# A change to a kernel

A Trainium2 kernel in raw Bass. Each change is traced through the code before it is run; then its result is given, and at the end why.

## The inputs

From the reference program:

~~~python
D_MODEL = 1024
BATCH = 1
SEQ = 512
DEPTH = 1
MIX_WIDTH = D_MODEL
ATT_WIDTH = MIX_WIDTH // 2
RWKV_WIDTH = MIX_WIDTH - ATT_WIDTH
HD_ATT = 64
H_ATT = ATT_WIDTH // HD_ATT
HD_RWKV = 64
H_RWKV = RWKV_WIDTH // HD_RWKV
Q_LORA = 256
KV_LATENT = 128
IDX_HEADS = 8
IDX_DIM = 64
TOPK_MAX = 256
Q_BLOCK = 128
NUM_BUCKETS = 32
MAX_DISTANCE = 128
DECAY_LORA = 64
AAA_LORA = 64
GATE_LORA = 160
GN_EPS = 64e-5
ATT_COLS = Q_LORA + KV_LATENT + IDX_DIM + IDX_HEADS
RWKV_COLS = 3 * RWKV_WIDTH + DECAY_LORA + AAA_LORA + GATE_LORA
IN_COLS = ATT_COLS + RWKV_COLS
D_FF = -(-8 * D_MODEL // 768) * 256
NORM_EPS = 1e-6
DEPTH_2 = 2
CHUNK = 64
RMS_EPS = 1e-6
D_FF_2 = 2816
POOL_WINDOWS = (2, 4, 8, 16)
POOL_GROUP = D_MODEL // 8
POOL_WIDTH = POOL_GROUP * len(POOL_WINDOWS)
FOX_HEADS = 8
FOX_HEAD_DIM = D_MODEL // (2 * FOX_HEADS)
FOX_WIDTH = FOX_HEADS * FOX_HEAD_DIM
AB_IN = POOL_WIDTH + 3 * FOX_WIDTH + FOX_HEADS
AB_MIX = POOL_WIDTH + FOX_WIDTH
MLA_HEADS = 16
MLA_V = 64
def setup_inputs(seed=0):
    out = dict(first_inputs(seed))
    for name, value in second_inputs(seed + 1).items():
        if name != "x":
            out[name + "_2"] = value
    return out
def setup_inputs(seed=0):
    import zlib
    import numpy as np
    out = dict(_drawn_inputs(seed))
    spreads = {}
    factors = {'mix_post_norm': 2.98,
     'ffn_post_norm': 3.696,
     'q_norm': 4.289,
     'kv_norm': 4.446,
     'idx_k_norm': 4.831,
     'w_decay_up': 8.0,
     'a0': 3.581,
     'k_k': 8.0,
     'k_a': 3.007,
     'ln_x_gain': 4.314,
     'ln_x_bias': 8.0,
     'mla_q_norm_2': 8.0,
     'mla_kv_norm_2': 8.0}
    for name, (base, spread) in spreads.items():
        noise = np.random.default_rng([zlib.crc32(name.encode()), seed]).standard_normal(out[name].shape)
        drawn = base * np.exp(spread * noise) if base else spread * noise
        out[name] = __import__('jax').numpy.asarray(drawn.astype(out[name].dtype))
    for name, factor in factors.items():
        out[name] = (out[name] * factor).astype(out[name].dtype)
    return out
~~~

## The kernel

This version passes the check below. Parts that the changes do not touch are left out, as marked.

~~~python
import math
from collections import namedtuple
from contextlib import ExitStack
import numpy as np
import concourse.bass as bass
from concourse import mybir
F32 = mybir.dt.float32
F32R = mybir.dt.float32r
I32 = mybir.dt.int32
ALU = mybir.AluOpType
ACT = mybir.ActivationFunctionType
AX = mybir.AxisListType
P = 128
T = 512
D = 1024
KD = D // P
F = 2816
KF = F // P
HD = 64
TB = T // P
# ... lines 21 to 46 left out
    at, out = base, {}
# ... lines 48 to 64 left out
    def add(self, name, count, src, marks=2, split=True, frees=None, halves=False):
# ... lines 66 to 74 left out
        self.slots, self.before, self.parts, self.count, self.half = [], [], [], [], []
# ... lines 76 to 108 left out
class Core:
# ... lines 110 to 117 left out
        self.x_squares, self.post_inv, self.next_inv, self.last_pair = (self.coef[:, a:b] for a, b in ((56, 60), (40, 44), (44, 48), (48, 50)))
# ... lines 119 to 124 left out
        self.banks = ctx.enter_context(nc.psum_tensor("bank", [P, 8, 512], F32))
        self.bank = [self.banks[:, i, :] for i in range(8)]
# ... lines 127 to 135 left out
    def k(self, name):
        a, b = CONST[name]
        return self.const[:, a:b]
    def p(self, name, i=0):
        return self.par[:, COL[name] + i:COL[name] + i + 1]
    def keep_clock(self, pe, bank, n):
        for _ in range(n):
            pe.matmul(bank[:, 0:P], self.k("ident"), self.k("ident"), start=True, stop=True)
# ... lines 144 to 160 left out
    def load(self, sp, n):
        at = 0
        for piece in self.plan.parts[n]:
            place, src = piece if isinstance(piece, tuple) else (None, piece)
# ... lines 165 to 170 left out
        self.K, self.src, self.dst, self.bank = K, src, dst, bank
# ... lines 172 to 184 left out
        K, d = self.K, self.dst
# ... lines 186 to 193 left out
        K = self.K
        K.nc.scalar.activation(K.warm[:, :], K.k("eps")[:, 0:1], ACT.Sqrt)
class Rstd:
    def __init__(self, K, st, tag, bank, out, width, sums=None):
        self.K, self.bank, self.out, self.width, self.sums = K, bank, out, width, sums
        self.col = st.sb(f"{tag}_root", [P, TB])
        self.value = K.bank[out][:, :]
        self.s_root, self.s_inv, self.s_out = st.sems(f"{tag}_root", f"{tag}_inverse", f"{tag}_spread")
    def root(self, act):
        K = self.K
        if self.sums:
            act.wait_ge(self.sums.s_sum, 1)
        K.nc.scalar.activation(self.col[:, :], K.bank[self.bank][:, 0:TB], ACT.Sqrt, bias=K.k("eps")[:, 0:1],
                               scale=1.0 / self.width).then_inc(self.s_root, 1)
# ... lines 208 to 211 left out
        K = self.K
# ... lines 213 to 221 left out
    def __init__(self, K, st, gain, exact=False):
        self.K, self.gain, self.exact = K, gain, exact
        self.s_sq, self.s_hh, self.s_lo, self.s_acc = st.sems("next_squared", "next_high", "next_low", "next_squares_added")
    def scalar(self, k):
        K = self.K
# ... lines 227 to 231 left out
        K = self.K
# ... lines 233 to 237 left out
        K = self.K
# ... lines 239 to 245 left out
class PostNorm:
    def __init__(self, K, st, coef, acc, sq):
        self.K, self.coef, self.acc, self.sq, self.col = K, coef, acc, sq, st.sb("post_col", [P, TB])
        self.s_sq, self.s_sum, self.s_root, self.s_inv, self.s_spread, self.s_x = st.sems(
            "post_squared", "post_summed", "post_root", "post_inverse", "post_spread", "x")
    def squares(self, act, prev):
        K = self.K
        act.wait_ge(prev.s_acc, 1)
        for m in range(2):
            act.wait_ge(prev.done[0], prev.done[1] - 1 + m)
            K.nc.scalar.activation(self.sq[m], K.h[:, KD - 2 + m, :], ACT.Square).then_inc(self.s_sq, 1)
    def sums(self, pe, prev):
        K = self.K
        pe.wait_ge(prev.s_acc, 1)
        pe.wait_ge(prev.done[0], prev.done[1] - 2)
        for m, x in enumerate([self.acc] + list(self.sq)):
            if m:
                if m == 1:
# ... lines 264 to 270 stand in the diff
        for b in range(TB):
            last = pe.matmul(K.bank[5][:, b * P:(b + 1) * P], self.col[:, b:b + 1].broadcast_to([P, P]), K.k("ident"), start=True, stop=True)
        last.then_inc(self.s_spread, 1)
# ... lines 274 to 280 stand in the diff
    def scale(self, dve, k):
        K = self.K
# ... lines 283 to 287 left out
        K = self.K
        K.nc.vector.tensor_tensor(K.x[:, k, :], K.bank[4 + 2 * (k % 2)][:, :], K.x[:, k, :], ALU.add).then_inc(self.s_x, 1)
class MixSums:
    def __init__(self, K, st, coef, room):
        self.K, self.coef = K, coef
        self.acc, self.sq, self.scaled, self.cross = room[0:3], room[3:5], room[5:7], room[7:9]
        self.s_h, self.s_sq, self.s_cross, self.s_acc, self.s_pair, self.s_own, self.s_sum, self.s_root = st.sems(
            "h", "squared", "crossed", "added", "pair", "own_sums", "sums", "root")
    def scalar(self, n, bank):
        K, act = self.K, self.K.nc.scalar
# ... lines 298 to 301 left out
        if n < KD - 1:
            act.activation(self.scaled[n % 2] if n else self.acc[1], bank, ACT.Square, scale=self.coef(n)).then_inc(self.s_sq, 1)
# ... lines 304 to 306 left out
        K = self.K
# ... lines 308 to 312 left out
    def pair(self, dve):
        K, c = self.K, self.coef(KD - 1)
        K.nc.vector.memset(K.last_pair[:, 0:1], 1.0)
        K.nc.vector.tensor_tensor(K.last_pair[:, 1:2], c, c, ALU.mult).then_inc(self.s_pair, 1)
    def add(self, pool):
# ... lines 318 to 321 left out
        for n in range(1, KD - 1):
            pool.wait_ge(self.s_sq, n + 1)
            p.tensor_tensor(self.acc[0], self.acc[0], self.sq[n % 2], ALU.add)
            p.tensor_tensor(self.acc[1], self.acc[1], self.scaled[n % 2], ALU.add)
            pool.wait_ge(self.s_cross, n + 1)
# ... lines 327 to 353 stand in the diff
class MixNorm:
    def __init__(self, K, st, coef, gain, shift):
        self.K, self.coef, self.gain, self.shift = K, coef, gain, shift
        self.s_u, self.s_root, self.s_inv, self.s_post, self.s_norm, self.s_h = st.sems(
            "new_squares", "root", "inverse", "post_spread", "norm_spread", "normed")
    def spread(self, pe):
        K = self.K
        for col, bank, s, first in ((K.post_inv, 5, self.s_post, None), (K.next_inv, 7, self.s_norm, self.s_inv)):
            if first:
                pe.wait_ge(first, 1)
            for b in range(TB):
                last = pe.matmul(K.bank[bank][:, b * P:(b + 1) * P], col[:, b:b + 1].broadcast_to([P, P]), K.k("ident"), start=True, stop=True)
            last.then_inc(s, 1)
# ... lines 367 to 375 stand in the diff
        v.tensor_tensor(u, u, K.x_squares, ALU.add)
        dve.drain()
        v.tensor_scalar(u, u, 0.0, None, ALU.max).then_inc(self.s_u, 1)
    def root(self, act):
        K = self.K
        act.wait_ge(self.s_u, 1)
        K.nc.scalar.activation(K.next_inv, K.next_inv, ACT.Sqrt, bias=K.k("eps")[:, 0:1], scale=1.0 / D).then_inc(self.s_root, 1)
    def inverse(self, dve):
        dve.wait_ge(self.s_root, 1)
        self.K.nc.vector.reciprocal(self.K.next_inv, self.K.next_inv).then_inc(self.s_inv, 1)
    def update(self, dve, k):
        K, v = self.K, self.K.nc.vector
# ... lines 388 to 402 left out
    def __init__(self, K, sec, st, first, defer=None, post=None, source=None, mix=None):
        self.K, self.nc, self.defer, self.source = K, K.nc, defer, source
# ... lines 405 to 407 left out
        self.mix = MixNorm(K, st, *mix) if mix else None
# ... lines 409 to 425 left out
        K, s = self.K, self.K.plan.segments[name]
# ... lines 427 to 438 left out
        K, s = self.K, self.K.plan.segments[name]
# ... lines 440 to 452 left out
        K, c = self.K, self.nc.scalar.copy
# ... lines 454 to 468 left out
        K = self.K
# ... lines 470 to 477 left out
        K = self.K
# ... lines 479 to 490 left out
        K, source, c = self.K, self.source, self.nc.scalar.copy
# ... lines 492 to 495 left out
        for at, k in enumerate(source.order):
# ... lines 497 to 502 left out
        K, source, v = self.K, self.source, self.nc.vector
        n = self.pieces
        source.make(dve, source.order[0])
        for at, k in enumerate(source.order):
# ... lines 507 to 522 left out
        K, s = self.K, self.K.plan.segments[name]
# ... lines 524 to 537 left out
        K = self.K
# ... lines 539 to 553 left out
        K, v = self.K, self.nc.vector
# ... lines 555 to 579 left out
        K = self.K
# ... lines 581 to 583 left out
        K = self.K
# ... lines 585 to 588 left out
        K = self.K
# ... lines 590 to 599 left out
        K = self.K
# ... lines 601 to 609 left out
    def feature(self, pe, k, wait, cols=slice(0, T)):
# ... lines 611 to 628 left out
    last, n = None, 0
# ... lines 630 to 637 left out
        last = pe.matmul(out, al, bh, start=False, stop=stop and cur is None)
# ... lines 639 to 658 left out
def product(pe, out, pairs, start=True, stop=True):
    for n, (a, b) in enumerate(pairs):
        last = pe.matmul(out, a, b, start=start and n == 0, stop=stop and n == len(pairs) - 1)
    return last
# ... lines 663 to 679 left out
    def __init__(self, K, name, hidden=False):
        self.K, self.st, self.parts, self.act = K, stage(K, name), [], None
# ... lines 682 to 685 left out
    def part(self, name):
        return self.st.enter_context(stage(self.K, name))
# ... lines 688 to 690 left out
        part.lead, part.follow = not self.parts, None
# ... lines 692 to 740 left out
    def __init__(self, K, st, name, first, at=0, count=None, rows=(6, 7), turned=5):
        self.K, self.nc, self.name, self.first = K, K.nc, name, first
        self.seg = K.plan.segments[name]
        self.at, self.count, self.rows, self.turned = at, count or self.seg["count"], rows, turned
# ... lines 745 to 748 left out
        K = self.K
# ... lines 750 to 755 left out
        K = self.K
# ... lines 757 to 762 left out
        K = self.K
# ... lines 764 to 782 left out
        K = self.K
# ... lines 784 to 787 left out
        K = self.K
# ... lines 789 to 791 left out
        K, v, mod, coef = self.K, self.nc.vector, self.K.mod, self.K.coef
# ... lines 793 to 802 left out
        self.K, self.R, self.nc, self.first = K, R, K.nc, first
        self.seg = K.plan.segments[name]
        self.at, self.count = at, count
# ... lines 806 to 808 left out
        K, R, v = self.K, self.R, self.nc.vector
# ... lines 810 to 814 left out
            v.tensor_tensor(R.sel[:, :], K.k("ident")[:, 0:n], K.k("ident")[:, 32:32 + n], ALU.add)
            for g in (2, 3):
                dve.drain()
                v.tensor_tensor(R.sel[:, :], R.sel[:, :], K.k("ident")[:, 32 * g:32 * g + n], ALU.add)
# ... lines 819 to 822 left out
        K, n, last_r = self.K, self.seg["n0"] + self.at + r, self.count - 1
# ... lines 824 to 843 left out
        K, n = self.K, self.count
# ... lines 845 to 850 left out
        K, v, mod, coef = self.K, self.nc.vector, self.K.mod, self.K.coef
# ... lines 852 to 857 left out
        self.K, self.nc, self.banks, self.turned = K, K.nc, banks, turned
# ... lines 859 to 862 left out
        K = self.K
# ... lines 864 to 871 left out
        K = self.K
        pick = K.k("heads").rearrange("p (h d) -> p h d", d=HD)[:, :, 0]
# ... lines 874 to 878 left out
        K = self.K
# ... lines 880 to 884 left out
        K = self.K
# ... lines 886 to 888 left out
        K, v, mod, coef = self.K, self.nc.vector, self.K.mod, self.K.coef
# ... lines 890 to 898 left out
        s_ident, s_x, s_zero, s_a, s_b, s_par, s_xt, s_xv, s_sq, s_sum, s_row, s_col, s_root = st.sems(
            "ident", "x_in", "zero", "rows_a_turned", "rows_b_turned", "par", "x_turned", "x_vector", "x_squared", "x_summed", "sums_out", "sums_turned", "root")
        s_rows, n_rows = st.sems("rows_a", "rows_b"), [0, 0]
        M = FirstModulation(K, st, "mod1", (6, 7), 5)
# ... lines 903 to 1003 left out
        K.norm_value = K.bank[6][:, :]
# ... lines 1005 to 1012 left out
def ffn_part(K, sec, name, residual, defer=None, ahead=None, exact=False, post=None, sums=None, mix=None):
    nc, plan = K.nc, K.plan
    st = sec.part(name)
    S = Split(K, sec, st, name, defer, post, mix=mix)
# ... lines 1017 to 1023 left out
    def sync(sp):
        K.stream(sp, plan.end(name) + RING)
# ... lines 1026 to 1036 stand in the diff
                if n >= LAG:
                    k = n - LAG
# ... lines 1039 to 1046 left out
        for t, c0, i0, steps in thirds:
# ... lines 1048 to 1080 left out
        for t, c0, i0, steps in thirds:
# ... lines 1082 to 1123 left out
        for t, c0, i0, steps in thirds:
# ... lines 1125 to 1172 left out
        for t, c0, i0, steps in thirds:
# ... lines 1174 to 1176 left out
                nc.gpsimd.tensor_tensor(ah[:, f, :], a[:, i % 2, :], K.k("ones")[:, 0:1].broadcast_to([P, T]), ALU.mult)
# ... lines 1178 to 1190 left out
    self.first, self.done, self.ahead, self.s_acc, self.hidden_read = (name, 0), (s_free, 8 * len(THIRDS)), nxt, s_acc, (s_al, 2 * sum(THIRDS))
    self.sync, self.tensor, self.scalar, self.vector, self.gpsimd = sync, tensor, scalar, vector, gpsimd
    sec.add(self)
def linear_part(K, sec, name, tiles, banks=8, scalar=lambda t: t % 2 == 1, extra=None, source=None, defer=None, ahead=None, sums=None):
# ... lines 1195 to 1198 left out
    at = lambda e, t: extra[e][t]() if e in extra and t in extra[e] else None
# ... lines 1200 to 1348 left out
class NormedSource:
# ... lines 1350 to 1362 left out
    def whole(self, pool, s_hl):
        K = self.K
        for k in range(KD):
            pool.wait_ge(s_hl, k + 1)
            K.nc.gpsimd.tensor_scalar(K.h[:, k, :], K.h[:, k, :], self.bias(k), None, ALU.add).then_inc(self.s_whole, 1)
def finish_part(K, sec, gain):
    nc = K.nc
    st, prev = sec.part("finish"), sec.parts[-1]
    out, col = K.h[:, :, :].rearrange("p (t half) n -> p t (half n)", half=2), st.sb("col", [P, TB])
    s_h, s_sq, s_sum, s_root, s_inv, s_t, s_cv, s_ca, s_d = st.sems(
        "gained", "squared", "summed", "root", "inverse", "turned", "copied_vector", "copied_scalar", "stored")
    h = K.fx + [K.x[:, 0, :], K.x[:, 1, :]]
    pieces = [(half, t) for half in range(2) for t in range(TB)]
    def scalar(act):
        for k in range(Ahead.DONE, KD):
# ... lines 1378 to 1384 stand in the diff
                act.wait_ge(s_t, n + 1)
                nc.scalar.mul(out[:, t, half * 512:half * 512 + 512], K.bank[4 * half + t][:, :], col[:, t:t + 1]).then_inc(s_ca, 1)
# ... lines 1387 to 1392 left out
    def vector(dve):
# ... lines 1394 to 1399 left out
        dve.wait_ge(s_root, 1)
        v.reciprocal(col[:, :], col[:, :]).then_inc(s_inv, 1)
# ... lines 1402 to 1407 left out
    def tensor(pe):
# ... lines 1409 to 1420 left out
        for m, squares in enumerate((0, 6, 7)):
# ... lines 1422 to 1428 stand in the diff
        for n in range(4, 7):
            turn(n, range(6, 8)).then_inc(s_t, 1)
        pe.wait_ge(s_root, 1)
# ... lines 1432 to 1442 left out
def in_proj_stage(K, M, norm, room, wiq):
# ... lines 1444 to 1461 left out
    def sems(st):
# ... lines 1463 to 1468 left out
        (box["wik_in"], box["part_done"], box["zero"], box["ik_pe"], box["ik"], box["sq"], box["sums"], box["root"], box["inv"],
         box["spread"], box["normed"], box["iq_pe"], box["iq"], box["dots"], box["relu"], box["acc"], box["scored"], box["masked"]) = st.sems(
# ... lines 1471 to 1478 left out
    sq = (room[:, 0, :], room[:, 1, :], room[:, 2, :], M.g[:, :])
# ... lines 1480 to 1482 left out
    def ik_product():
        pe.wait_ge(box["wik_in"], 16)
        pe.wait_ge(source.s_whole, KD)
        product(pe, K.bank[6][0:72, :], [(box["wik"][:, k, :], K.h[:, k, :]) for k in range(KD)]).then_inc(box["ik_pe"], 1)
    def ik_out():
        dve.wait_ge(K.const_in, 16)
        dve.wait_ge(box["ik_pe"], 1)
        for half in (slice(0, 64), slice(64, P)):
# ... lines 1491 to 1496 stand in the diff
        act.wait_ge(box["read"], 3)
        for n in range(3):
            square(n)
        act.wait_ge(box["ik"], 1)
# ... lines 1501 to 1519 stand in the diff
            last = pe.matmul(K.bank[bank][:, b * P:(b + 1) * P], box["col"][:, at + b:at + b + 1].broadcast_to([P, P]), K.k("ident"), start=True, stop=True)
# ... lines 1521 to 1588 left out
    def helper(e, t, bank):
        seg, j, m, _, _, shape, _, _ = tiles[t]
# ... lines 1591 to 1597 left out
        nc.scalar.activation(box["part"][0:shape[0], t % 2, 1:T + 1], bank[0:shape[0], :], ACT.Copy,
                             scale=K.p("mu_rkv", mus[t])[0:shape[0], :]).then_inc(box["part_done"], 1)
# ... lines 1600 to 1609 left out
IDX_D = 64
# ... lines 1611 to 1622 left out
def dsa_front_stage(K, A, M, y):
    nc, io = K.nc, K.io
    with stage(K, "front") as st:
# ... lines 1626 to 1632 left out
        wg, wg2, root = st.sb("wg", [P, 512]), st.sb("wg2", [32, 512]), st.sb("root", [P, 4, 8])
        rk, sq = K.h[:, 0:4, :], K.h[:, 4:8, :]
        gate, bonus = M.rkv[:, 4:8, :], M.rkv[:, 0:4, :]
        s_far, s_sh, s_step, s_ev = st.sems("far", "shifted", "step", "step_out")
        s_gate_in, s_rk, s_mean, s_centred, s_sum, s_bonus, s_sq, s_var, s_root, s_inv, s_spread, s_done = st.sems(
# ... lines 1638 to 1672 left out
        with nc.Block() as block:
# ... lines 1674 to 1683 left out
            def _(pe):
# ... lines 1685 to 1702 left out
                def mean(p):
                    if p >= 2:
                        pe.wait_ge(s_centred, p - 1)
                    pe.matmul(K.bank[5 + p % 2][:, :], K.k("heads"), y[:, 4 + p, :], start=True, stop=True).then_inc(s_mean, 1)
                def bonus_sum(p):
                    pe.wait_ge(s_rk, p + 1)
                    if p < 2:
                        pe.wait_ge(s_centred, p + 3)
# ... lines 1711 to 1721 stand in the diff
                        pe.wait_ge(s_inv, 1)
# ... lines 1723 to 1758 left out
                spread(3)
# ... lines 1760 to 1766 stand in the diff
                    act.wait_ge(s_step, n + 1)
# ... lines 1768 to 1770 left out
                def square(p):
                    act.wait_ge(s_centred, p + 1)
                    nc.scalar.activation(sq[:, p, :], y[:, 4 + p, :], ACT.Square).then_inc(s_sq, 1)
# ... lines 1774 to 1780 left out
                square(3)
# ... lines 1782 to 1788 stand in the diff
            @block.vector
            def _(dve):
# ... lines 1791 to 1796 left out
                def centre(p):
                    yt = y[:, 4 + p, :]
                    dve.wait_ge(s_mean, p + 1)
                    v.scalar_tensor_tensor(yt, K.bank[5 + p % 2][:, :], -1.0 / HD, yt, ALU.mult, ALU.add).then_inc(s_centred, 1)
# ... lines 1801 to 1818 left out
                dve.wait_ge(s_root, 1)
# ... lines 1820 to 1832 left out
def attention_stage(K, name, H, rows, q, k, v, vw, dest, bias=None, prep=None, decay=None, loads=None):
# ... lines 1834 to 1837 left out
    with stage(K, name) as st:
# ... lines 1839 to 1845 left out
        width = lambda n: (items[n][1] + 1) * P
# ... lines 1847 to 1863 left out
        with nc.Block() as block:
# ... lines 1865 to 1869 left out
            def _(pe):
                for j in range(NP + 3):
                    if j < NP:
                        if j >= 2:
                            pe.wait_ge(s_biased, j - 1)
                        for n in (2 * j, 2 * j + 1):
                            h, i = items[n]
                            ins = pe.matmul(K.bank[n % 4][:, 0:width(n)], q(h, i), k(h, width(n)), start=True, stop=decay is None)
                            if decay is None:
                                ins.then_inc(s_score, 1)
                        for n in (2 * j, 2 * j + 1) if decay else ():
                            h, i = items[n]
                            a, b = decay(h, i, width(n))
                            pe.matmul(K.bank[n % 4][:, 0:width(n)], a, b, start=False, stop=True).then_inc(s_score, 1)
                    if j in (2, 3):
                        K.keep_clock(pe, K.bank[6], 3)
                    if 2 <= j <= NP + 1:
                        for m in (2 * j - 4, 2 * j - 3):
                            pe.wait_ge(s_norm, m + 1)
                            if m >= 2:
                                pe.wait_ge(s_pt, m - 1)
                            for s in range(items[m][1] + 1):
                                last = pe.transpose(K.bank[4 + m % 2][:, s * P:(s + 1) * P], S[:, m % 6, s * P:(s + 1) * P], K.k("ident"))
# ... lines 1893 to 1912 left out
            def _(pool):
                if prep:
                    for n, (h, i) in enumerate(items):
                        if n >= 4:
                            pool.wait_ge(s_biased, n // 2 - 1)
                        prep(pool, bm[:, n % 4, 0:width(n)], h, i).then_inc(s_bm, 1)
# ... lines 1919 to 2066 left out
HALVES = (slice(0, HD), slice(HD, P))
# ... lines 2068 to 2085 left out
class Window:
# ... lines 2087 to 2091 left out
    def blocks(self, by_chunk):
        for b in range(TB):
            for q, h in ((0, 0), (1, 1), (0, 1), (1, 0)):
                rows, col, out, z = (HALVES[q], h, HALVES[h], q) if by_chunk else (HALVES[h], q, HALVES[q], h)
                yield rows, slice((2 * b + col) * C, (2 * b + col + 1) * C), out, self.first + z, b * C
    def cross(self, pe, terms, by_chunk, part=0):
# ... lines 2098 to 2137 left out
def rwkv_round_stage(K, M, A, R, rnd, y, loads):
# ... lines 2139 to 2142 left out
    with stage(K, f"rwkv{rnd}") as st:
        root, oka = st.sb("root", [P, 2, 8]), st.sb("oka", [P, 2])
        S = st.sb("state", [P, 2, 2, HD])
        s_lora, s_sig, s_kk, s_sq, s_norm, s_root, s_inv, s_spread, s_scan, s_exp, s_grow, s_ready, s_late, s_v, s_vt = st.sems(
# ... lines 2147 to 2159 left out
        def done(e, *names):
            for sem, order in ((s_dve, BY_VECTOR), (s_act, BY_SCALAR)):
                n = max([order.index(x) + 1 for x in names if x in order], default=0)
                if n:
                    e.wait_ge(sem, n)
        def made(e, name):
            e.wait_ge(s_pe, PRODUCTS.index(name) + 1)
        with nc.Block() as block:
# ... lines 2168 to 2173 left out
            def _(pe):
# ... lines 2175 to 2178 left out
                pe.wait_ge(R.wl_in, 32)
# ... lines 2180 to 2190 stand in the diff
                    pe.wait_ge(s_inv, e + 1)
                    for b in range(TB):
                        for h, hh in enumerate(HALVES):
                            last = pe.matmul(K.bank[2 + e][hh, b * P:(b + 1) * P],
                                             root[:, e, 2 * b + h:2 * b + h + 1].broadcast_to([P, HD]), K.k("ident"), start=True, stop=True)
# ... lines 2196 to 2203 left out
                if rnd == 0:
# ... lines 2205 to 2210 stand in the diff
                if rnd == 0:
# ... lines 2212 to 2287 left out
                middle.cross(pe, [(W[0]("bht"), W[0]("T")), (W[0]("kht"), W[0]("vt"))], True)
                put("ZY0", middle.cross(pe, [(W[0]("T"), W[0]("rb")), (W[0]("vt"), W[0]("rk"))], True, part=1))
                done(pe, "F1", "G1")
                put("DQ1", chain[0].cross_two(pe, W[1]("X"), W[1], "bht", "rb", True))
# ... lines 2292 to 2297 stand in the diff
                    for e in range(2):
# ... lines 2299 to 2301 left out
                        if c < NCH - 1:
                            for hh in HALVES:
                                last = pe.matmul(K.bank[b0 + c % 2][hh, 0:HD], w("nt")[hh, cc], before[hh, :], start=True, stop=True)
                            last.then_inc(s_sp, 1)
                        for hh in HALVES:
# ... lines 2307 to 2312 stand in the diff
                for h in range(1, 8):
# ... lines 2314 to 2319 left out
            def _(dve):
# ... lines 2321 to 2338 left out
                for e in range(2):
                    dve.wait_ge(s_root, e + 1)
                    v.tensor_scalar(root[:, e, :], root[:, e, :], 1e-12, None, ALU.max)
                    dve.drain()
                    v.reciprocal(root[:, e, :], root[:, e, :]).then_inc(s_inv, 1)
# ... lines 2344 to 2439 left out
                for c in range(1, NCH - 1):
                    for e in range(2):
                        dve.wait_ge(s_sp, 2 * (c - 1) + e + 1)
                        v.tensor_tensor(S[:, e, c % 2, :], K.bank[4 * e + c % 2][:, 0:HD], W[e]("at")[:, c * C:(c + 1) * C], ALU.add).then_inc(s_sv, 1)
# ... lines 2444 to 2450 left out
            def _(act):
# ... lines 2452 to 2455 left out
                if rnd == 0:
                    a.activation(K.warm[:, :], K.k("eps")[:, 0:1], ACT.Sqrt)
                for e in range(2):
                    act.wait_ge(s_kk, e + 1)
# ... lines 2460 to 2466 stand in the diff
                for e, p in enumerate(ps):
                    act.wait_ge(s_lora, 2 * e + 2)
                    a.activation(W[e]("bht"), K.bank[4 * e + 1][:, :], ACT.Sigmoid, bias=K.p("a0", p)).then_inc(s_sig, 1)
                if rnd == 0:
                    index.queries_out(act, 0)
                for e in range(2):
                    act.wait_ge(s_scan, e + 1)
                    a.activation(chunks(W[e]("T"))[:, :, 1:C], chunks(W[e]("kht"))[:, :, 0:C - 1], ACT.Exp, scale=NEG_SQRT_E).then_inc(s_exp, 1)
                    a.activation(W[e]("rk"), W[e]("kht"), ACT.Exp, scale=-NEG_SQRT_E).then_inc(s_exp, 1)
                for e in range(2):
                    act.drain()
                    a.activation(W[e]("kht"), W[e]("kht"), ACT.Exp, scale=NEG_SQRT_E).then_inc(s_grow, 1)
# ... lines 2479 to 2538 left out
def ab_in_stage(K, B, gain, y):
# ... lines 2540 to 2569 left out
    def window(pool):
        acc = box["acc"]
# ... lines 2572 to 2575 left out
        for g in range(4):
# ... lines 2577 to 2586 left out
            nc.gpsimd.tensor_tensor(acc[:, (g + 1) % 2, PAD:PAD + 16], cur[:, PAD:PAD + 16], box["window"][:, g, :], ALU.mult)
            pool.drain()
            nc.gpsimd.tensor_tensor(dif(g), acc[:, (g + 1) % 2, PAD:], B.u[:, g, PAD:], ALU.subtract).then_inc(box["pool"], 1)
# ... lines 2590 to 2596 stand in the diff
        pe.wait_ge(box["root"], 1)
# ... lines 2598 to 2609 left out
    def token_root():
# ... lines 2611 to 2617 stand in the diff
        dve.wait_ge(box["wh"], 1)
        dve.tensor_tensor(box["lo"][:, :, :], wf[:, :, :], box["hi"][:, :, :].bitcast(F32), ALU.subtract).then_inc(box["wl"], 1)
    def forget_out():
        dve.wait_ge(box["mask"], 16)
        one_hot, pick, e = K.k("ident")[0:104, :], box["pick"], box["e"]
# ... lines 2623 to 2664 left out
def mixer2(K, gain):
    nc = K.nc
    with ExitStack() as st:
# ... lines 2668 to 2679 left out
        attention_stage(K, "fox", 8, HD, lambda h, i: B.q[r(h), h // 2, i * P:(i + 1) * P], lambda h, w: B.k[r(h), h // 2, 0:w],
                        lambda h, s: B.v[:, s, h * 64:(h + 1) * 64], 64, lambda h, i: y[:, 4 + h // 2, i * P:(i + 1) * P],
                        bias=lambda h, i: B.mask[:, 384 - i * P:384 - i * P + (i + 1) * P],
                        decay=lambda h, i, w: (B.fq[d(h), h // 2, i * P:(i + 1) * P], B.fk[d(h), 0:w]))
ROPE = 32
QK = 96
# ... lines 2686 to 2828 left out
    def product(self, pe, i, out, feats, start, rows=range(4), stop=True, shared=False):
        h, l = self.hi(i), self.lo(i)
        for k in rows:
            xh, xl = feats(k)
            w = slice(k * P, (k + 1) * P)
            pe.matmul(out, h[:, w], xh, start=start and k == 0, stop=False, skip_group_check=shared)
            pe.matmul(out, h[:, w], xl, start=False, stop=False, skip_group_check=shared)
            last = pe.matmul(out, l[:, w], xh, start=False, stop=stop and k == 3, skip_group_check=shared)
        return last
# ... lines 2838 to 2862 left out
    def part(self, name):
        return self.st.enter_context(stage(self.K, name))
# ... lines 2865 to 2868 left out
class NextOperands:
# ... lines 2870 to 2990 left out
    def column_sums(self, pe):
# ... lines 2992 to 3003 stand in the diff
    def spread(self, pe):
# ... lines 3005 to 3073 left out
class PostOperands(NextOperands):
# ... lines 3075 to 3082 left out
    def post_scalar(self, act, B):
        K = self.K
        for m in range(2):
            self.nc.scalar.activation(self.post_sq[m], K.h[:, KD - 2 + m, :], ACT.Square).then_inc(self.s_post_sq, 1)
        for i in range(self.ITEMS):
# ... lines 3088 to 3094 stand in the diff
            self.nc.scalar.mul(K.fh[:, k, :], K.x[:, k, :], self.gain(k)).then_inc(self.s_hi, 1)
            self.nc.scalar.activation(K.h[:, k, :], K.x[:, k, :], ACT.Square).then_inc(self.s_sq, 1)
    def post_tensor(self, pe):
        K = self.K
        for m, x in enumerate([self.acc] + list(self.post_sq)):
            if m:
                if m == 1:
# ... lines 3102 to 3108 stand in the diff
        for b in range(TB):
            last = pe.matmul(K.bank[5][:, b * P:(b + 1) * P], self.post_col[:, b:b + 1].broadcast_to([P, P]), K.k("ident"), start=True, stop=True)
        last.then_inc(self.s_post_spread, 1)
        K.keep_clock(pe, K.bank[0], 10)
    def post_vector(self, dve, B):
# ... lines 3114 to 3118 left out
        v.reciprocal(self.post_col[:, :], self.post_col[:, :]).then_inc(self.s_post_inv, 1)
# ... lines 3120 to 3191 left out
def ffn_blocks(K, sec, name, ahead, operands=False, exact=False, plain_tiles=PLAIN):
# ... lines 3193 to 3197 left out
    place = {step: n for n, step in enumerate(order)}
# ... lines 3199 to 3402 left out
def mla_in_blocks(K, sec, R, gain):
# ... lines 3404 to 3413 left out
    sq = [K.h[:, n, :] for n in range(1, 4)]
# ... lines 3415 to 3418 left out
    col = st.sb("col", [P, 8])
# ... lines 3420 to 3424 left out
    def tensor(pe):
# ... lines 3426 to 3431 left out
        for j in range(4):
            pe.wait_ge(B.s_low, base + j + 1)
            B.two(pe, base + j, [K.bank[m][:, :] for m in range(2)], lambda k: feature(2 * j + k, True), j == 0, j == 3).then_inc(B.s_used, 1)
            if j == 2:
                pe.wait_ge(s_add, 1)
                pe.matmul(K.bank[7][:, :], K.k("ones"), K.h[:, 0, :], start=True, stop=True).then_inc(s_sum, 1)
        for j in range(2):
            pe.wait_ge(B.s_low, base + 4 + j + 1)
            B.product(pe, base + 4 + j, K.bank[2][:, :], lambda k: feature(4 * j + k, False), j == 0, stop=j == 1).then_inc(B.s_used, 1)
        pe.wait_ge(s_wl, 1)
        product3(pe, K.bank[5][0:64, :], (((wr_hi[:, k, :], wr_lo[:, k, :]), feature(k, False)) for k in range(KD))).then_inc(s_rope, 1)
# ... lines 3443 to 3449 stand in the diff
        K.keep_clock(pe, K.bank[4], 3)
        pe.wait_ge(s_inv, 1)
        for at, bank in ((0, 4), (4, 7)):
            for b in range(TB):
                ins = pe.matmul(K.bank[bank][:, b * P:(b + 1) * P], col[:, at + b:at + b + 1].broadcast_to([P, P]), K.k("ident"),
                                start=True, stop=True)
            ins.then_inc(s_spread, 1)
    def scalar(act):
# ... lines 3458 to 3467 left out
        nc.scalar.activation(K.rs[:, :], K.bank[7][:, :], ACT.Sqrt, bias=K.k("eps")[:, 0:1], scale=1.0 / D).then_inc(s_root, 1)
        for n in range(3):
            act.wait_ge(s_out, n + 1)
# ... lines 3471 to 3477 stand in the diff
        act.activation(R.cos[:, :], ang, ACT.Sin, scale=0.5)
    def vector(dve):
# ... lines 3480 to 3492 left out
        dve.wait_ge(s_root, 1)
# ... lines 3494 to 3523 left out
def mla_prep_stage(K, B):
# ... lines 3525 to 3527 left out
    scale = QK ** -0.5
# ... lines 3529 to 3801 left out
~~~

## The check

Each version is built for the chip and then run in the instruction-level simulator with its race detector on. The run must end, and the outputs must be finite and agree with the reference within bounds. A version can fail by a data race, a semaphore race, a deadlock, NaN or inf, wrong values, a read of memory that it has not written, or a refusal by the build. The simulator fills memory that was never written with NaN and refuses most reads of bytes that still belong to an earlier tile. The race detector takes semaphore waits and drains, with what follows from them, as order. Queue order serves between TensorE's matmuls and transposes, except in the row-tile case below; on another engine it does not order a compute instruction's write after an earlier compute instruction's read, whatever the distance. It also counts as data races, when nothing orders them, two engines on one PSUM bank and 32-partition quadrant, reads included; two matmuls from different row tiles of one tiling mode into one bank and quadrant; and two Pool instructions in which different Q7 cores both read or both write the same 16 partitions, the cores being counted from each operand's start partition. A wait on an engine's compute instruction covers its earlier compute instructions. Most reads of SBUF or PSUM bytes last written under another tensor's name are refused, padding included.

## Change 1, to the kernel above

~~~diff
--- before.py
+++ after.py
@@ -264,7 +264,7 @@
                     K.keep_clock(pe, K.bank[0], 2)
                 pe.wait_ge(self.s_sq, m)
             for b in range(TB):
-                last = pe.matmul(K.bank[4][:, b:b + 1], x[:, b * P:(b + 1) * P], K.k("ones")[:, 0:1], start=m == b == 0, stop=m == 2 and b == TB - 1)
+                last = pe.matmul(K.bank[4][:, b * P:(b + 1) * P], x[:, b * P:(b + 1) * P], K.k("ones"), start=m == b == 0, stop=m == 2 and b == TB - 1)
         last.then_inc(self.s_sum, 1)
         K.keep_clock(pe, K.bank[0], 3)
         pe.wait_ge(self.s_inv, 1)
@@ -274,7 +274,7 @@
     def root(self, act):
         K = self.K
         act.wait_ge(self.s_sum, 1)
-        K.nc.scalar.activation(self.col[:, :], K.bank[4][:, 0:TB], ACT.Sqrt, bias=K.k("eps")[:, 0:1], scale=1.0 / D).then_inc(self.s_root, 1)
+        K.nc.scalar.activation(self.col[:, :], K.bank[4][:, 0:T:P], ACT.Sqrt, bias=K.k("eps")[:, 0:1], scale=1.0 / D).then_inc(self.s_root, 1)
     def inverse(self, dve):
         dve.wait_ge(self.s_root, 1)
         self.K.nc.vector.reciprocal(self.col[:, :], self.col[:, :]).then_inc(self.s_inv, 1)
@@ -327,27 +327,27 @@
             p.tensor_tensor(self.acc[2], self.acc[2], self.cross[n % 2], ALU.add)
             pool.drain().then_inc(self.s_acc, 1)
     def sums(self, pe):
-        K, last, ones = self.K, (KD - 1) % 2, self.K.k("ones")[:, 0:1]
-        col = lambda a, b: K.bank[6][:, a:b]
+        K, last, ones = self.K, (KD - 1) % 2, self.K.k("ones")
+        col = lambda a, b: K.bank[6][:, a * HD:b * HD]
         part = lambda x, b: x[:, b * P:(b + 1) * P]
         pe.wait_ge(self.s_acc, KD - 1)
         for b in range(TB):
-            pe.matmul(col(2 * b, 2 * b + 1), part(self.acc[0], b), ones, start=b == 0, stop=False)
-            pe.matmul(col(2 * b + 1, 2 * b + 2), part(self.acc[1], b), ones, start=False, stop=False)
+            pe.matmul(col(2 * b, 2 * b + 1), part(self.acc[0], b), ones[:, 0:HD], start=b == 0, stop=False)
+            pe.matmul(col(2 * b + 1, 2 * b + 2), part(self.acc[1], b), ones[:, 0:HD], start=False, stop=False)
         pe.wait_ge(self.s_pair, 1)
         pe.wait_ge(self.s_sq, KD)
         for b in range(TB):
-            ins = pe.matmul(col(2 * b, 2 * b + 2), part(self.sq[last], b), K.last_pair, start=False, stop=b == TB - 1)
+            ins = pe.matmul(col(2 * b, 2 * b + 2), part(self.sq[last], b), K.last_pair.unsqueeze(2).broadcast_to([P, 2, HD]), start=False, stop=b == TB - 1)
         ins.then_inc(self.s_own, 1)
         pe.wait_ge(self.s_cross, KD)
         for b in range(TB):
-            pe.matmul(K.bank[4][:, b:b + 1], part(self.acc[2], b), ones, start=True, stop=False)
-            ins = pe.matmul(K.bank[4][:, b:b + 1], part(self.cross[last], b), ones, start=False, stop=True)
+            pe.matmul(K.bank[4][:, b * P:(b + 1) * P], part(self.acc[2], b), ones, start=True, stop=False)
+            ins = pe.matmul(K.bank[4][:, b * P:(b + 1) * P], part(self.cross[last], b), ones, start=False, stop=True)
         ins.then_inc(self.s_sum, 1)
     def root(self, act):
         K = self.K
         act.wait_ge(self.s_own, 1)
-        K.nc.scalar.activation(K.post_inv, K.bank[6][:, 0:8:2], ACT.Sqrt, bias=K.k("eps")[:, 0:1], scale=1.0 / D).then_inc(self.s_root, 1)
+        K.nc.scalar.activation(K.post_inv, K.bank[6][:, 0:T:P], ACT.Sqrt, bias=K.k("eps")[:, 0:1], scale=1.0 / D).then_inc(self.s_root, 1)
     def inverse(self, dve):
         dve.wait_ge(self.s_root, 1)
         self.K.nc.vector.reciprocal(self.K.post_inv, self.K.post_inv)
@@ -367,9 +367,9 @@
     def new_squares(self, dve):
         K, v = self.K, self.K.nc.vector
         u, r = K.next_inv, K.post_inv
-        v.tensor_tensor(u, K.bank[6][:, 1:8:2], r, ALU.mult)
+        v.tensor_tensor(u, K.bank[6][:, HD:T:P], r, ALU.mult)
         dve.drain()
-        v.scalar_tensor_tensor(u, K.bank[4][:, 0:TB], 2.0, u, ALU.mult, ALU.add)
+        v.scalar_tensor_tensor(u, K.bank[4][:, 0:T:P], 2.0, u, ALU.mult, ALU.add)
         dve.drain()
         v.tensor_tensor(u, u, r, ALU.mult)
         dve.drain()
@@ -1026,11 +1026,11 @@
     def tensor(pe):
         two = lambda w, l, k: [(w[:, k, m * P:(m + 1) * P], l[:, k, m * P:(m + 1) * P]) for m in range(2)]
         def first_chunks():
-            K.keep_clock(pe, K.bank[0], 10 if mix else 8)
+            K.keep_clock(pe, K.bank[0], 24 if mix else 8)
             gate, up = S.chunk(pe, name, 0, WC), None
             for n in range(KD + LAG):
-                if mix and n in (2, 3):
-                    K.keep_clock(pe, K.bank[2], 7 if n == 2 else 3)
+                if mix and n in (1, 2, 3):
+                    K.keep_clock(pe, K.bank[2], 3 if n == 3 else 7)
                 if n < KD:
                     for last in product3_row(pe, [K.bank[0][:, :], K.bank[1][:, :]], two(*gate, n), S.feature(pe, n, True), n):
                         last.then_inc(K.tiles_done, 1)
@@ -1378,7 +1378,7 @@
             act.wait_ge(prev.done[0], prev.done[1] - KD + k + 1)
             nc.scalar.activation(K.h[:, k, :], K.x[:, k, :], ACT.Square).then_inc(s_sq, 1)
         act.wait_ge(s_sum, 1)
-        nc.scalar.activation(col[:, :], K.bank[7][:, 0:TB], ACT.Sqrt, bias=K.k("eps")[:, 0:1], scale=1.0 / D).then_inc(s_root, 1)
+        nc.scalar.activation(col[:, :], K.bank[7][:, 0:T:P], ACT.Sqrt, bias=K.k("eps")[:, 0:1], scale=1.0 / D).then_inc(s_root, 1)
         act.wait_ge(s_inv, 1)
         for n, (half, t) in enumerate(pieces):
             if t % 2:
@@ -1422,7 +1422,7 @@
             if m:
                 pe.wait_ge(s_sq, m)
             for t in range(TB):
-                last = pe.matmul(K.bank[7][:, t:t + 1], K.h[:, squares, t * P:(t + 1) * P], K.k("ones")[:, 0:1],
+                last = pe.matmul(K.bank[7][:, t * P:(t + 1) * P], K.h[:, squares, t * P:(t + 1) * P], K.k("ones"),
                                  start=m == t == 0, stop=m == 2 and t == TB - 1)
         last.then_inc(s_sum, 1)
         pe.wait_ge(s_h, 2)
@@ -1491,6 +1491,7 @@
             dve.tensor_copy(M.ik[half, :], K.bank[6][0:64, :])
         dve.tensor_copy(box["iwt"], K.bank[6][64:72, :])
         dve.drain().then_inc(box["ik"], 1)
+    sum_places = K.bank[6][:, :], K.bank[7][:, 0:256], K.bank[7][:, 256:448]
     def square(n):
         act.activation(sq[n], latents[n], ACT.Square).then_inc(box["sq"], 1)
     def squares():
@@ -1501,19 +1502,21 @@
         square(3)
     def sums():
         pe.wait_ge(box["sq"], 4)
-        for at, tiles_in in ((0, (0, 1)), (4, (2,)), (8, (3,))):
+        for place, tiles_in in zip(sum_places, ((0, 1), (2,), (3,))):
             for b in range(TB):
-                product(pe, K.bank[7][:, at + b:at + b + 1], [(sq[n][:, b * P:(b + 1) * P], K.k("ones")[:, 0:1]) for n in tiles_in])
+                width = place.shape[1] // TB
+                product(pe, place[:, b * width:(b + 1) * width], [(sq[n][:, b * P:(b + 1) * P], K.k("ones")[:, 0:width]) for n in tiles_in])
         for b in range(TB):
-            last = pe.transpose(K.bank[7][:, 16 + 8 * b:24 + 8 * b], box["iwt"][:, b * P:(b + 1) * P], K.k("ident")[0:8, 0:8])
+            last = pe.transpose(K.bank[7][:, 480 + 8 * b:488 + 8 * b], box["iwt"][:, b * P:(b + 1) * P], K.k("ident")[0:8, 0:8])
         last.then_inc(box["sums"], 1)
     def roots():
         act.wait_ge(box["sums"], 1)
-        for at, width in ((0, 256), (4, 128), (8, 128)):
-            act.activation(box["col"][:, at:at + 4], K.bank[7][:, at:at + 4], ACT.Sqrt, bias=K.k("eps")[:, 0:1], scale=1.0 / width).then_inc(box["root"], 1)
+        for n, width in ((0, 256), (1, 128), (2, 128)):
+            at, place = 4 * n, sum_places[n]
+            act.activation(box["col"][:, at:at + 4], place[:, 0:place.shape[1]:place.shape[1] // TB], ACT.Sqrt, bias=K.k("eps")[:, 0:1], scale=1.0 / width).then_inc(box["root"], 1)
     def inverses():
         dve.wait_ge(box["root"], 3)
-        dve.tensor_scalar(M.iw[:, :], K.bank[7][:, 16:48], (8 * IDX_D) ** -0.5, None, ALU.mult)
+        dve.tensor_scalar(M.iw[:, :], K.bank[7][:, 480:512], (8 * IDX_D) ** -0.5, None, ALU.mult)
         dve.reciprocal(box["col"][:, :], box["col"][:, :]).then_inc(box["inv"], 1)
     def spread(at, bank):
         for b in range(TB):
@@ -1711,11 +1714,12 @@
                     else:
                         pe.wait_ge(s_bonus, p - 1)
                     pe.matmul(K.bank[5 + p % 2][:, :], K.k("heads"), rk[:, p, :], start=True, stop=True).then_inc(s_sum, 1)
-                pick = K.k("heads").rearrange("p (h d) -> p h d", d=HD)[:, :, 0]
+                pick = K.k("heads").rearrange("p (h d) -> p h d", d=HD)[:, :, 0:32]
                 def variance(p):
                     pe.wait_ge(s_sq, p + 1)
                     for b in range(TB):
-                        last = pe.matmul(K.bank[7][:, 8 * p + 2 * b:8 * p + 2 * b + 2], sq[:, p, b * P:(b + 1) * P], pick, start=True, stop=True)
+                        at = (p % 2) * 256 + b * HD
+                        last = pe.matmul(K.bank[p // 2][:, at:at + HD], sq[:, p, b * P:(b + 1) * P], pick, start=True, stop=True)
                     last.then_inc(s_var, 1)
                 def spread(p):
                     if p == 0:
@@ -1760,7 +1764,7 @@
                 for n in range(n_q + 3, len(steps)):
                     step(n)
                 pe.wait_ge(s_ev, len(steps) - 2)
-                K.keep_clock(pe, K.bank[2 + len(steps) % 3], 10)
+                K.keep_clock(pe, K.bank[2 + len(steps) % 3], 30)
             @block.scalar
             def _(act):
                 def step(n):
@@ -1782,7 +1786,7 @@
                 for n in range(n_wuk + 2, n_gate + 2):
                     step(n)
                 act.wait_ge(s_var, 4)
-                nc.scalar.activation(root[:, :, :].rearrange("p a b -> p (a b)"), K.bank[7][:, 0:32], ACT.Sqrt, bias=K.k("eps")[:, 1:2],
+                nc.scalar.activation(root[:, :, :].rearrange("p a b -> p (a b)"), K.banks.rearrange("p b n -> p (b n)")[:, 0:1024:32], ACT.Sqrt, bias=K.k("eps")[:, 1:2],
                                      scale=1.0 / HD).then_inc(s_root, 1)
                 for n in range(n_gate + 2, len(steps)):
                     step(n)
@@ -2180,11 +2184,10 @@
                 for e, p in enumerate(ps):
                     pe.matmul(K.bank[4 * e][:, :], R.wl[0:64, p * P:(p + 1) * P], M.wa[0:64, :], start=True, stop=True).then_inc(s_lora, 1)
                     pe.matmul(K.bank[4 * e + 1][:, :], R.wl[64:128, p * P:(p + 1) * P], M.wa[64:128, :], start=True, stop=True).then_inc(s_lora, 1)
-                pick = K.k("heads").rearrange("p (h d) -> p h d", d=HD)[:, :, 0]
                 for e in range(2):
                     pe.wait_ge(s_sq, e + 1)
                     for b in range(TB):
-                        last = pe.matmul(K.bank[2 + e][:, 2 * b:2 * b + 2], W[e]("akt")[:, b * P:(b + 1) * P], pick, start=True, stop=True)
+                        last = pe.matmul(K.bank[2 + e][:, b * P:(b + 1) * P], W[e]("akt")[:, b * P:(b + 1) * P], K.k("heads"), start=True, stop=True)
                     last.then_inc(s_norm, 1)
                 mod.chunk(pe, 0)
                 for e in range(2):
@@ -2205,6 +2208,7 @@
                     index.queries(pe, 1)
                 else:
                     mod.chunk(pe, 3)
+                K.keep_clock(pe, K.bank[1], 8)
                 for e in range(2):
                     pe.wait_ge(s_ready, e + 1)
                     put(f"T{e}", chain[e].cross(pe, [(W[e]("A"), W[e]("B"))], False))
@@ -2292,6 +2296,8 @@
                 spare.cross(pe, [(W[1]("bht"), W[1]("T")), (W[1]("kht"), W[1]("vt"))], True)
                 put("ZY1", spare.cross(pe, [(W[1]("T"), W[1]("rb")), (W[1]("vt"), W[1]("rk"))], True, part=1))
                 assert order == PRODUCTS, (order, PRODUCTS)
+                done(pe, "Q0")
+                K.keep_clock(pe, K.bank[4], 4)
                 done(pe, "Q1", "Y1")
                 for c in range(1, NCH):
                     cc = slice(c * C, (c + 1) * C)
@@ -2307,6 +2313,8 @@
                             last = pe.matmul(K.bank[b0 + 2][hh, cc], before[hh, :], w("RT")[hh, cc], start=True, stop=True)
                         if c == NCH - 1:
                             last.then_inc(s_sp, 1)
+                    if c in (2, 4):
+                        K.keep_clock(pe, K.bank[7], 1)
                 K.keep_clock(pe, K.bank[1], 6)
             @block.gpsimd
             def _(pool):
@@ -2460,7 +2468,7 @@
                     a.activation(W[e]("akt"), W[e]("at"), ACT.Square).then_inc(s_sq, 1)
                 for e in range(2):
                     act.wait_ge(s_norm, e + 1)
-                    a.activation(root[:, e, :], K.bank[2 + e][:, 0:8], ACT.Sqrt).then_inc(s_root, 1)
+                    a.activation(root[:, e, :], K.bank[2 + e][:, 0:T:HD], ACT.Sqrt).then_inc(s_root, 1)
                 for e, p in enumerate(ps):
                     act.wait_ge(s_lora, 2 * e + 1)
                     a.activation(W[e]("vt"), K.bank[4 * e][:, :], ACT.Sigmoid, bias=K.p("w0", p)).then_inc(s_sig, 1)
@@ -2590,7 +2598,7 @@
     def token_sum():
         pe.wait_ge(box["split"].s_root, 1)
         for b in range(TB):
-            last = pe.matmul(K.bank[7][:, b:b + 1], K.h[:, 0, b * P:(b + 1) * P], K.k("ones")[:, 0:1], start=True, stop=True)
+            last = pe.matmul(K.bank[7][:, b * P:(b + 1) * P], K.h[:, 0, b * P:(b + 1) * P], K.k("ones"), start=True, stop=True)
         last.then_inc(box["sum"], 1)
     def forget():
         S = box["split"]
@@ -2611,7 +2619,7 @@
         act.wait_ge(box["w"], 16)
         act.copy(box["hi"][:, :, :], wf[:, :, :]).then_inc(box["wh"], 1)
         act.wait_ge(box["sum"], 1)
-        act.activation(box["col"][:, :], K.bank[7][:, 0:TB], ACT.Sqrt, bias=K.k("eps")[:, 0:1], scale=1.0 / D).then_inc(box["root"], 1)
+        act.activation(box["col"][:, :], K.bank[7][:, 0:T:P], ACT.Sqrt, bias=K.k("eps")[:, 0:1], scale=1.0 / D).then_inc(box["root"], 1)
     def token_inverse():
         dve.wait_ge(box["root"], 1)
         dve.reciprocal(box["col"][:, :], box["col"][:, :]).then_inc(box["inv"], 1)
@@ -2992,12 +3000,12 @@
         K = self.K
         pe.wait_ge(self.s_acc, KD - 1)
         for b in range(TB):
-            last = pe.matmul(K.bank[6][:, b:b + 1], K.h[:, 0, b * P:(b + 1) * P], K.k("ones")[:, 0:1], start=True, stop=True)
+            last = pe.matmul(K.bank[6][:, b * P:(b + 1) * P], K.h[:, 0, b * P:(b + 1) * P], K.k("ones"), start=True, stop=True)
         last.then_inc(self.s_sum, 1)
     def root(self, act):
         K = self.K
         act.wait_ge(self.s_sum, 1)
-        K.nc.scalar.activation(self.col[:, :], K.bank[6][:, 0:TB], ACT.Sqrt, bias=K.k("eps")[:, 0:1], scale=1.0 / D).then_inc(self.s_root, 1)
+        K.nc.scalar.activation(self.col[:, :], K.bank[6][:, 0:T:P], ACT.Sqrt, bias=K.k("eps")[:, 0:1], scale=1.0 / D).then_inc(self.s_root, 1)
     def inverse(self, dve):
         dve.wait_ge(self.s_root, 1)
         self.nc.vector.reciprocal(self.col[:, :], self.col[:, :]).then_inc(self.s_inv, 1)
@@ -3088,7 +3096,7 @@
             B.high(act, i)
             if i == 3:
                 act.wait_ge(self.s_post_sum, 1)
-                self.nc.scalar.activation(self.post_col[:, :], K.bank[4][:, 0:TB], ACT.Sqrt, bias=K.k("eps")[:, 0:1],
+                self.nc.scalar.activation(self.post_col[:, :], K.bank[4][:, 0:T:P], ACT.Sqrt, bias=K.k("eps")[:, 0:1],
                                           scale=1.0 / D).then_inc(self.s_post_root, 1)
         for j, k in enumerate(self.ORDER):
             act.wait_ge(self.s_x, j + 1)
@@ -3102,7 +3110,7 @@
                     K.keep_clock(pe, K.bank[0], 2)
                 pe.wait_ge(self.s_post_sq, m)
             for b in range(TB):
-                last = pe.matmul(K.bank[4][:, b:b + 1], x[:, b * P:(b + 1) * P], K.k("ones")[:, 0:1], start=m == b == 0, stop=m == 2 and b == TB - 1)
+                last = pe.matmul(K.bank[4][:, b * P:(b + 1) * P], x[:, b * P:(b + 1) * P], K.k("ones"), start=m == b == 0, stop=m == 2 and b == TB - 1)
         last.then_inc(self.s_post_sum, 1)
         K.keep_clock(pe, K.bank[0], 3)
         pe.wait_ge(self.s_post_inv, 1)
@@ -3443,7 +3451,7 @@
         pe.wait_ge(s_latent, 3)
         for at, tiles_in in ((0, (0, 1)), (4, (2,))):
             for b in range(TB):
-                ins = product(pe, K.bank[6][:, at + b:at + b + 1], [(sq[n][:, b * P:(b + 1) * P], K.k("ones")[:, 0:1]) for n in tiles_in])
+                ins = product(pe, K.bank[6][:, (at + b) * HD:(at + b + 1) * HD], [(sq[n][:, b * P:(b + 1) * P], K.k("ones")[:, 0:HD]) for n in tiles_in])
             if at == 0:
                 K.keep_clock(pe, K.bank[4], 3)
         ins.then_inc(s_latents, 1)
@@ -3471,7 +3479,7 @@
             act.activation(sq[n], latents[n], ACT.Square).then_inc(s_latent, 1)
         act.wait_ge(s_latents, 1)
         for at, width in ((0, 256), (4, 128)):
-            act.activation(col[:, at:at + 4], K.bank[6][:, at:at + 4], ACT.Sqrt, bias=K.k("eps")[:, 0:1], scale=1.0 / width).then_inc(s_roots, 1)
+            act.activation(col[:, at:at + 4], K.bank[6][:, at * HD:(at + 4) * HD:HD], ACT.Sqrt, bias=K.k("eps")[:, 0:1], scale=1.0 / width).then_inc(s_roots, 1)
         act.wait_ge(s_ang, 1)
         act.activation(R.sin[:, :], ang, ACT.Sin)
         act.drain()
~~~

### Trace

1. The hunks in order.
- PostNorm.sums/root: bank 4 takes four 128-column products with `ones`; the root reads `0:T:P`.
- MixSums.sums/root and MixNorm.new_squares: bank 6 in 64-column pieces, bank 4 in 128-column pieces, strided reads.
- ffn first_chunks: 24 warm-up matmuls on bank 0, 7 more on bank 2 at n=1.
- finish_part: bank 7 wide sums.
- in_proj: sums go to bank 6 (512 columns) and bank 7 0:256 and 256:448; turned weights at 480:512.
- front: variances move from bank 7 to banks 0 and 1; the closing clock goes from 10 to 30.
- rwkv: wide norm in banks 2+e, local `pick` removed, `keep_clock` on bank 1 (8), bank 4 (4) and bank 7 (1, twice).
- token_sum, NextOperands, PostOperands, mla: wide sums and strided reads.

2. PostNorm. For b=0..3 the output is columns 0:128 to 384:512, one bank exactly. `start=m == b == 0` clears the bank's bits once. The first pass over b=1..3 has no start and meets clear bits, so it overwrites; m=1,2 add. The Trainium skill's PSUM page gives that rule: `first_mm` clears bits over the whole 2 KiB bank, and a later matmul overwrites where the bit is clear. Columns 0,128,256,384 each hold one block's sum, and `[:, 0:T:P]` picks four, matching `col [P, TB]`. PostOperands has the same shape and its ACT read changed likewise.

3. MixSums. `col(2b,2b+1)` is 128b:128b+64, and `col(2b+1,2b+2)` is 128b+64:128b+128. The final pair product writes 128 columns from `last_pair.unsqueeze(2).broadcast_to([P, 2, HD])`: 64 copies of 1.0, then 64 of c². Its output has 128 elements against 2*64 in the moving operand, so counts agree. Reads: `0:T:P` gives the plain sums, and `HD:T:P` gives 64,192,320,448, the scaled sums. Old columns 0:8:2 and 1:8:2 map exactly. Does bank 4's `start=True` at each b damage an earlier b? It clears bits only, and block b's two matmuls end before block b+1 starts, so the data stay. The read `0:T:P` fits.

4. first_chunks. Bank 0 already took warm-ups at this place; 24 instead of 10 alters only duration. At n=1, can bank 2 still be read by an earlier engine? The new call follows the n=0 row, whose `S.feature(pe, 0, True)` needs a normed feature. That depends on MixNorm's root and so on sums that waited `s_sq` and `s_cross` at KD. The previous tile readers printed in MixSums are thereby done. The first write of bank 2 by the up chunk was already after n=3.

5. finish. Bank 7 is also the eighth piece's transpose bank. Turns 0..6 use other banks; `pe.wait_ge(s_root, 1)` follows `turn(n, range(6, 8))` for n=4..6, so the root's read precedes the eighth turn. The strided read selects the four sums.

6. in_proj. Widths: 512/4=128, 256/4=64, 192/4=48. Places end at 448; transposes occupy 480+8b up to 512. No overlap. Bank 6 earlier held `ik_pe`; does DVE still read it? `ik_out` ends in a drain that raises `ik`; ACT waits `ik` before `square(3)`; PE waits `sq`≥4. That chain orders the new bank 6 writes. ACT reads place strides 128, 64, 48, four values each; DVE waits root 3 before reading 480:512. Other bank 6 users within the left-out helper tables cannot be checked beyond this.

7. front. `pick` is now [P,2,32], and the output has 64 columns. For p=0: bank 0, 0:256; p=1: bank 0, 256:512; p=2,3: bank 1. Element index 256p+64b+32h divided by 32 is 8p+2b+h, so `0:1024:32` yields 32 values in the former order. `K.banks.rearrange` merges two contiguous free dims in a [P,8,512] tensor; partitions stay in dim 0. The call is on the tensor itself rather than on a slice; the language allows a tensor to be rearranged. Are banks 0 and 1 live? Printed users are 2..4 for steps (`2 + len(steps) % 3`) and 5,6 for means. The spread's bank is unseen, but it waits `s_inv`, after the ACT read. Any bank 0 or 1 use by "far" and "shifted" work would lie in left-out lines.

8. rwkv norm. Heads times akt gives columns 128b+64h+d; `0:T:HD` gives eight values in order 2b+h, as `root[:, e, :]` wants. The spread into 2+e waits `s_inv`, after the ACT read. The removed `pick` has no printed later use in this stage.

9. rwkv bank 1 clock. ACT reads bank 1 in the e=0 sigmoid (`K.bank[4 * e + 1]`). PE's printed earlier waits, `s_inv` at e+1, follow only the Sqrts, which ACT issues before the sigmoids. Does a wait stand between? The new call comes after left-out lines 2196 to 2203 and after `index.queries(pe, 1)` or `mod.chunk(pe, 3)`. In round 0, ACT's `queries_out(act, 0)` sits behind the sigmoids, so a bank hand-back there would cover them. In round 1 the waits are not printed. This is open; the deciding lines are left out.

10. Bank 4 and 7 clocks. `done(pe, "Q0")` precedes the bank 4 use; the full wait on Q1 and Y1 follows. The next printed writer of bank 4 is c=2 with e=1, later on the same queue. Q0's place in bank 4's reads is not printed, but the wait names Q0. Bank 7: the loop uses b0 to b0+2, thus 0..2 and 4..6, so bank 7 is idle after Q1 and Y1; two clocks at c=2 and 4 touch no live column.

11. token_sum, NextOperands and mla. Four wide products each in token_sum and NextOperands; mla uses (at+b)*64, up to 512, read with stride 64 at 0 and 256. `start` per product clears only bits, and each product ends before the next.

12. Weighing. Every changed sum has a matching strided read, and every count agrees. The riskiest new access is the bank 1 clock of step 9, against ACT's sigmoid read; its ordering rests on left-out waits, with the round 0 hand-back the nearest printed support. No printed line shows a fault, so a pass is forecast, with a PSUM bank race as the main alternative.

Verdict before the run: it passes the check (chance of passing: 66 in 100).

### Result

The version failed with a data race.

~~~text
PsumBankConflict: PSUM bank conflict (core 0): PE WRITE(bank) and the earlier Activation READ(bank) both use PSUM bank 1, partitions 0-31, and nothing orders them: the earlier instruction is Activation instruction #148 and engine PE is only synchronized with Activation instructions through #146.
Prior Instruction I-4086 : ACT Activation wait:S[rwkv1_lora]>=2 out=[dt.float32@spare_set+4096:[[11264, 128], [1, 512]]] in=[dt.float32@bank_set+512:[[4096, 128], [1, 512]], dt.float32@par_set+97:[[208, 128], [1, 1]], 1, 0] func=ActivationFunctionType.Sigmoid  update:S[rwkv1_sigmoid]++1
Current Instruction I-2875 :  PE Matmult out=[dt.float32@bank_set+512:[[4096, 128], [1, 128]]] in=[dt.float32@const_set:[[1798, 128], [1, 128]], dt.float32@const_set:[[1798, 128], [1, 128]]] start_tensor_calc=True stop_tensor_calc=True tile_size=(128, 128) tile_position=(0, 0) 
~~~

## Trying a fix

Step 9 left this open. In `rwkv1`, PE's `K.keep_clock(pe, K.bank[1], 8)` meets Activation #148, the e=0 `a0` sigmoid, while PE is ordered only through #146. That sigmoid raises `s_sig` third, after two `w0` sigmoids, so the clock needs a wait for 3.

~~~diff
--- before.py
+++ after.py
@@ -2209,4 +2209,5 @@
                 else:
                     mod.chunk(pe, 3)
+                pe.wait_ge(s_sig, 3)
                 K.keep_clock(pe, K.bank[1], 8)
                 for e in range(2):
~~~

The third `s_sig` increment belongs to the sigmoid that reads bank 1, so the wait orders that read before the clock. No deadlock is expected: the `s_norm` and `s_lora` products behind the three sigmoids are issued earlier on PE. Round 0 likely ran the bank 4 and 7 clocks cleanly. The remaining risk is a later fault that this race hid, in the front stage or the second layer, where bank users are left out. Chance of passing: 77 in 100.

The patched version passed the check.

The run confirms that a wait for the third `s_sig` increment closes the race, and the check found no deadlock or later fault; the patched version was not run on a chip. The patch cures the fault and keeps the eight-matmul clock on bank 1. It gives up the overlap of that clock with the sigmoids it now waits for. No other printed place needs the same mend.

## Why change 1 failed

The deciding rule is the check's: two engines on one PSUM bank and 32-partition quadrant need an order, reads included. The Trainium skill's PSUM page also states it. Before the change no clock wrote the bank at this point, and the next printed PE work, the `T` products, stood behind `pe.wait_ge(s_ready, e + 1)`.

On a chip it would do harm when the two overlap: the page reports PSUM_COLLISION and wrong data for the reader. A clock that ran first would also overwrite the lora product. Neither was run on a chip.

The trace in hindsight. Step 9 found the place and asked the right question, then left it open, and step 12 forecast a pass with "No printed line shows a fault". It was assumed that some wait covered round 1. For round 0 a "bank hand-back there" after `queries_out(act, 0)` was supposed, and round 1 has no such call.

The printed code already weighed the other way. The change adds a write with no wait of its own. The last printed PE wait before the clock, on `s_inv`, stops at the Sqrts, and the next printed one, on `s_ready`, comes after it. Step 10 shows the contrast: there the added bank 4 clock comes with `done(pe, "Q0")`. The bank 4 and bank 7 clocks and the wide sums stand in the patched version, so the findings on them agree with that run.

To carry over. When a change adds a filler matmul to a PSUM bank, find the accesses by other engines, reads and writes, to that bank and its quadrants, and the order that places each before or after the filler, whether by one wait or by what follows from several. A wait on an instruction before the access does not show that the access has finished.
